# Two-layer network: delta-rule mixer, memory attention, dense FFN, pooling, routed experts

A Trainium2 kernel in raw Bass, and a series of changes to it. Each change is traced through the code, then its result is given.

Each engine has its own instruction stream in one block, and named semaphores order the streams. The sync engine streams dense weights through three `ring` slots and expert weights through seven, and reloads a slot only after a count shows its last reader is done. The expert loop makes `n_rounds * E` steps. In a step the tensor engine makes the up products in banks 0 to 3, transposes the hidden chunks through banks 4 and 5, and forms the down product in banks 6 and 7; the scalar engine applies `Silu` and copies results out, and the vector engine multiplies the halves and adds the combined result into `h`. A last `norm` produces `y`, which the pool engine stores.

## The inputs

The reference program's inputs, by name, type and shape:

~~~text
x_prompt: float32 [1, 256, 1024]
x_sample: float32 [8, 1, 1024]
state_dn: float32 [1, 8, 8, 128, 128]
state_dn_conv: float32 [1, 8, 3, 3072]
state_pool: float32 [1, 8, 15, 1024]
cache_mem_k: float32 [2, 8, 256, 4, 128]
cache_mem_v: float32 [2, 8, 256, 4, 128]
mem_prompt: float32 [1, 256, 1024]
a_norm1: float32 [1, 1024]
a_w_in: float32 [1, 1024, 4624]
a_conv_w: float32 [1, 4, 3072]
a_a_log: float32 [1, 8]
a_dt_bias: float32 [1, 8]
a_o_norm: float32 [1, 128]
a_w_out: float32 [1, 1536, 1024]
a_norm2: float32 [1, 1024]
a_ffn_wi: float32 [1, 1024, 5632]
a_ffn_wo: float32 [1, 2816, 1024]
b_norm1: float32 [1, 1024]
b_w_in: float32 [1, 1024, 1536]
b_pool_w: float32 [1, 4, 256, 256]
b_pool_scale: float32 [1, 1024]
b_w_out: float32 [1, 1536, 1024]
b_norm2: float32 [1, 1024]
b_router: float32 [1, 1024, 8]
b_moe_wi: float32 [1, 8, 1024, 7168]
b_moe_wo: float32 [1, 8, 3584, 1024]
m_norm: float32 [2, 1024]
m_w_k: float32 [2, 1024, 512]
m_w_v: float32 [2, 1024, 512]
final_norm: float32 [1024]
~~~

## The kernel

This version passes the check below. Parts that the changes do not touch are left out, as marked.

~~~python
from contextlib import ExitStack
import numpy as np
import concourse.bass as bass
from concourse import mybir
F32 = mybir.dt.float32
I32 = mybir.dt.int32
ALU = mybir.AluOpType
ACT = mybir.ActivationFunctionType
AX = mybir.AxisListType.X
P = 128
D = 1024
KD = D // P
SEQ, NS = 256, 8
T = SEQ + NS
H = 8
NCH = SEQ // P
CW = 4
CT = 24
PRE = CW - 1 + SEQ + CW * NS
ACTW = PRE - (CW - 1)
S0 = SEQ + CW - 1
XH = 4
NM = 256
MT = NM // P
BH = NS * XH
DBH = NS * H
FF = 2816
FT = FF // P
E = 8
FE = 3584
FCN = FE // 512
KE = FE // P
C = P
ROUNDS = -(-T // C)
PW = 15
PCOL = PW + SEQ + (PW + 1) * NS
EPS = 1e-6
SLOT = 4096
RING = 7
RING_A = 3
PERX = 21
NLVL = 7
DENSE = ([("a_in", i) for i in range(9)] + [("mkv", i) for i in range(4)]
         + [("kc0", i) for i in range(2)] + [("vc0", i) for i in range(2)]
         + [("state", i) for i in range(2)]
         + [("a_out", i) for i in range(4)] + [("wi", i) for i in range(11)]
         + [("wo", i) for i in range(8)] + [("b_in", i) for i in range(3)] + [("pool", 0)]
         + [("kc1", i) for i in range(2)] + [("vc1", i) for i in range(2)]
         + [("b_out", i) for i in range(4)])
ND = len(DENSE)
AT = {c: n for n, c in enumerate(DENSE)}
WIDTH = {"a_in": 4096, "mkv": 4096, "kc0": 4096, "vc0": 4096, "state": 4096, "a_out": 3072,
         "wi": 4096, "wo": FT * P, "b_in": 4096, "pool": 2048, "kc1": 4096, "vc1": 4096,
         "b_out": 3072}
assert ND % RING_A == 0
CIDENT, CTRI, CSTRI, CNEG, CLVL = 0, P, 2 * P, 3 * P, 4 * P
CIOTA = CLVL + NLVL * P
CTIE = CIOTA + P
CINV = CTIE + E * E
CN = CINV + 4 * 16
GA1, GA2, GB1, GB2, GFIN, GM0, GM1, GPS = (8 * i for i in range(8))
GON = 64
GTAP = 65
GALOG = GTAP + CT * CW
GDT = GALOG + H
GN = GDT + H
def build(nc, ins, outs):
    ctx = ExitStack()
    with ctx:
        def sb(name, n, dt=F32):
            return ctx.enter_context(nc.sbuf_tensor(name, [P, n], dt))
        def sem(name):
            return ctx.enter_context(nc.semaphore(name))
# ... lines 74 to 82 left out
        ubuf = sb("ubuf", KD * T)
        ring = sb("ring", RING * SLOT)
        GEN = 1056 + 3168 + 4 * 1024 + 648 + 8100
        gen = sb("gen", GEN)
        PP = [ctx.enter_context(nc.psum_tensor(f"PP{i}", [P, 1024], F32)) for i in range(4)]
        def bank(b):
            return PP[b // 2][:, (b % 2) * 512:(b % 2) * 512 + 512]
# ... lines 90 to 95 left out
        u = ubuf[:, :].rearrange("p (k t) -> p k t", k=KD)
        def cut(buf, at, n):
            return buf[:, at:at + n]
        arena = RING_A * SLOT
        pre = cut(ring, arena, CT * PRE).rearrange("p (m c) -> p m c", m=CT)
        act = cut(ring, arena + CT * PRE, CT * ACTW).rearrange("p (m c) -> p m c", m=CT)
        z = cut(ring, arena + CT * (PRE + ACTW), H * T).rearrange("p (m c) -> p m c", m=H)
        assert CT * (PRE + ACTW) + H * T <= (RING - RING_A) * SLOT
        hid = cut(ring, arena, FT * T).rearrange("p (m c) -> p m c", m=FT)
        DTb, MTb, MLb, Xb, PTb, Sb = (cut(ring, arena + 1024 * i, 1024) for i in range(6))
        cq = cut(gen, 0, XH * T).rearrange("p (m c) -> p m c", m=XH)
        cat = cut(gen, 1056, 12 * T).rearrange("p (m c) -> p m c", m=12)
# ... lines 108 to 110 left out
        SC = 8968
        SCN = GEN - SC
# ... lines 113 to 126 left out
        DS = SC + 4096
# ... lines 128 to 157 left out
        NSTX = (ROUNDS + 1) * E
# ... lines 159 to 179 left out
        def s(name):
            if name not in names:
                names[name] = sem(name)
            return names[name]
        block = ctx.enter_context(nc.Block())
        def read_by(n):
            kind, i = DENSE[n]
            return {"a_in": ("ain_mm", 4 * (i + 1)), "mkv": ("mkv_mm", 6 * (i // 2) + (4, 6)[i % 2]),
                    "kc0": ("cache_mm", i + 1), "vc0": ("cache_mm", i + 3), "state": ("state_mm", i + 1),
                    "a_out": ("aout_mm", 2 * (i + 1)), "wi": ("wi_mm", 2 * (i + 1)), "wo": ("wo_mm", i + 1),
                    "b_in": ("bin_mm", 4 * (i + 1)), "pool": ("pm_mm", 8),
                    "kc1": ("cache_mm", i + 5), "vc1": ("cache_mm", i + 7), "b_out": ("bout_mm", 2 * (i + 1))}[kind]
        def arrived(eng, n):
            eng.wait_ge(slot_loaded[n % RING_A], 16 * (n // RING_A + 1))
            return ring[:, (n % RING_A) * SLOT:(n % RING_A) * SLOT + WIDTH[DENSE[n][0]]]
        def moe_arrivals(c):
            slot = c % RING
            return slot, 16 * (ND // RING_A if slot < RING_A else 0) + 16 * (c // RING + 1)
        wi_e = ins["wi_e"].rearrange("e (k p) n -> e p k n", p=P)
        wo_e = ins["wo_e"].rearrange("e (k p) n -> e p k n", p=P)
        def expert_source(e, c):
            if c < 2 * FCN:
                at = (c % 2) * FE + (c // 2) * 512
                return wi_e[e, :, :, at:at + 512] if isinstance(e, int) else \
                    wi_e[bass.ds(e, 1), :, :, at:at + 512].rearrange("e p k n -> p (e k) n")
            kc = c - 2 * FCN
            return wo_e[e, :, 4 * kc:4 * kc + 4, :] if isinstance(e, int) else \
                wo_e[bass.ds(e, 1), :, 4 * kc:4 * kc + 4, :].rearrange("e p k n -> p (e k) n")
        def expert_slot(c):
            at = (c % RING) * SLOT
            n = 512 if c < 2 * FCN else 1024
            return ring[:, at:at + SLOT].rearrange("p (k n) -> p k n", n=n)
        def new_state(v, g):
            i, n = g // 8, AT["state", g // 8]
            at = (n % RING_A) * SLOT + (g % 8) * 512
            v.wait_ge(s("sd_outer"), g + 1)
            for x in range(4):
                sl = ring[:, at + x * P:at + (x + 1) * P]
                ins_ = v.scalar_tensor_tensor(out=sl, in0=sl, scalar=sgb[:, 4 * g + x:4 * g + x + 1],
                                              in1=bank(2 + g % 2)[:, x * P:(x + 1) * P], op0=ALU.mult, op1=ALU.add)
            ins_.then_inc(s("state_new"), 1)
        @block.sync
        def _(sp):
            def expert_read(c, st):
                if c < 0:
                    sp.wait_ge(s("down_mm"), st * FCN + (c + 1))
                elif c < 2 * FCN:
                    sp.wait_ge(s("up_mm"), st * (2 * FCN) + (c + 1))
                else:
                    sp.wait_ge(s("down_mm"), st * FCN + (c - 2 * FCN + 1))
            sp.dma_start(hbuf[:, :], ins["x"]).then_inc(s("x_loaded"), 16)
            sp.dma_start(gains[:, :], ins["gains"]).then_inc(s("gains_loaded"), 16)
            sp.dma_start(consts[:, :], ins["consts"]).then_inc(s("consts_loaded"), 16)
            sp.dma_start(wba[:, :], ins["wba"]).then_inc(s("wba_loaded"), 16)
            for n, (kind, i) in enumerate(DENSE):
                if n == 3:
                    sp.dma_start(memT, ins["mem"].rearrange("p (k t) -> p k t", k=KD)).then_inc(s("mem_loaded"), 16)
                    sp.dma_start(convio[:, 0:576], ins["convbuf"]).then_inc(s("convbuf_loaded"), 16)
                    sp.dma_start(router[:, :], ins["router"]).then_inc(s("router_loaded"), 16)
                if n >= RING_A:
                    name, count = read_by(n - RING_A)
                    sp.wait_ge(s(name), count)
                    if DENSE[n - RING_A][0] == "state":
                        sp.wait_ge(s(f"state_stored{DENSE[n - RING_A][1]}"), 16)
                at = (n % RING_A) * SLOT
                sp.dma_start(ring[:, at:at + WIDTH[kind]], ins[kind][i]).then_inc(slot_loaded[n % RING_A], 16)
            for c in range(PERX):
                if c < RING_A:
                    name, count = read_by(ND - RING_A + c)
                    sp.wait_ge(s(name), count)
                elif c < RING:
                    sp.wait_ge(s("wo_mm"), KD)
                else:
                    expert_read(c - RING, 0)
                sp.dma_start(expert_slot(c), expert_source(0, c)).then_inc(slot_loaded[c % RING], 16)
            def step(e, st):
                for c in range(PERX):
                    expert_read(c - RING, st)
                    sp.dma_start(expert_slot(c), expert_source(e, c)).then_inc(slot_loaded[c % RING], 16)
            with sp.Fori(1, E) as e:
                step(e, e)
            sp.wait_ge(s("steps_known"), 1)
            n_rounds = sp.value_load(nsteps_i[0:1, 0:1], min_val=1, max_val=ROUNDS)
            with sp.If(n_rounds > 1):
                with sp.Fori(1, n_rounds) as r:
                    with sp.Fori(0, E) as e:
                        step(e, r * E + e)
            sp.wait_ge(s("kv_stored"), 64)
            sp.wait_ge(s("S_stored"), 16)
            sp.wait_ge(s("state_stored0"), 16)
            sp.wait_ge(s("state_stored1"), 16)
            sp.wait_ge(s("outputs_stored"), 48)
        @block.gpsimd
        def _(pool):
            pool.memset(ones[:, :], 1.0).then_inc(s("ones_set"), 1)
            pool.memset(epsc[:, :], EPS).then_inc(s("ones_set"), 1)
            def store(dst, src):
                pool.dma_start(dst, src).then_inc(s("outputs_stored"), 16)
            pool.wait_ge(s("mem_kv"), 16)
            for l in range(2):
                pool.dma_start(outs["mk"][l], mk[l]).then_inc(s("kv_stored"), 16)
                pool.dma_start(outs["mv"][l], mv[l]).then_inc(s("kv_stored"), 16)
            pool.wait_ge(s("conv_state"), 2)
            store(outs["conv"], convio)
            pool.wait_ge(s("S_done"), 2)
            pool.dma_start(outs["S"], Sb).then_inc(s("S_stored"), 16)
            for i in range(2):
                pool.wait_ge(s("state_new"), 8 * (i + 1))
                at = (AT["state", i] % RING_A) * SLOT
                pool.dma_start(outs["state"][i], ring[:, at:at + SLOT]).then_inc(s(f"state_stored{i}"), 16)
            pool.wait_ge(s("norm_u"), 32)
            pool.dma_start(poolbuf, ins["poolbuf"]).then_inc(s("poolbuf_loaded"), 16)
            pool.wait_ge(s("pool_state"), 2)
            store(outs["pool"], pst)
            pool.wait_ge(s("norm_u"), 56)
            store(outs["y"], ubuf[:, :])
        @block.scalar
        def _(a):
            own = [0]
            def link(ins_):
                own[0] += 1
                ins_.then_inc(s("act_own"), 1)
                a.wait_ge(s("act_own"), own[0])
            def norm(i, src, n, ready, scale, eps_in=epsc, sqb=None, rtb=None):
                sqb = sq if sqb is None else sqb
                rtb = rt if rtb is None else rtb
                for k in range(KD):
                    ready(k)
                    a.activation(sqb[:, k * n:(k + 1) * n], src[:, k, :], ACT.Square).then_inc(s("norm_sq"), 1)
                a.wait_ge(s("norm_ss"), i + 1)
                a.activation(rtb[:, 0:n], bank(0)[:, 0:n], ACT.Sqrt, bias=epsc[:, 0:1], scale=scale)\
                    .then_inc(s("norm_rt"), 1)
            a.wait_ge(s("ones_set"), 2)
# ... lines 313 to 332 left out
            def silu_of(m):
                a.wait_ge(s("conv_done"), m + 1)
                a.activation(act[:, m, :], act[:, m, :], ACT.Silu).then_inc(s("conv_silu"), 1)
            for t in range(36):
# ... lines 337 to 341 left out
                elif t < 32:
                    a.activation(z[:, t - CT, :], src[:, 0:T], ACT.Silu).then_inc(s("ain_out"), 1)
                else:
                    a.activation(cq[:, t - 32, :], src[:, 0:T], ACT.Copy).then_inc(s("ain_out"), 1)
                if 8 <= t < 32:
# ... lines 347 to 437 left out
            for t in range(12):
                a.wait_ge(s("bin_mm"), t + 1)
                if t < 8:
                    a.activation(pin[:, t, PW:PW + SEQ], bank(t % 8)[:, 0:SEQ], ACT.Copy)
                    a.activation(psm_in[:, t, :, PW], bank(t % 8)[:, SEQ:T], ACT.Copy).then_inc(s("bin_out"), 1)
                else:
                    a.activation(cq[:, t - 8, :], bank(t % 8)[:, 0:T], ACT.Copy).then_inc(s("bin_out"), 1)
            for t in range(8):
# ... lines 446 to 449 left out
                    .then_inc(s("pm_cat"), 1)
            attention(1)
            norm(4, h, T, lambda k: a.wait_ge(s("bout_h"), k + 1), 1.0 / D, sqb=fsq, rtb=frt)
            a.wait_ge(s("outputs_stored"), 32)
            for t in range(3):
                n = P if t < 2 else NS
                a.wait_ge(s("xt_mm"), t + 1)
                a.activation(xtok[0:n, t, :], PP[1 + t][0:n, :], ACT.Copy).then_inc(s("xt_out"), 1)
            a.wait_ge(s("rt_mm"), 1)
            a.wait_ge(s("rout_zero"), 1)
            a.activation(rout[:, 0:16], bank(0)[:, 0:16], ACT.Copy).then_inc(s("rt_out"), 1)
            a.activation(rout[0:NS, 16:24], bank(0)[0:NS, 16:24], ACT.Copy).then_inc(s("rt_out"), 1)
            a.wait_ge(s("rt_sub"), 1)
            a.activation(rr[1], rr[1], ACT.Exp).then_inc(s("rt_exp"), 1)
            a.wait_ge(s("gat_mm"), 1)
            a.activation(xs, PP[1][:, :].rearrange("p (k c) -> p k c", k=KD), ACT.Copy).then_inc(s("xs_ready"), 1)
            a.wait_ge(s("steps_known"), 1)
            n_rounds = a.value_load(nsteps_i[0:1, 0:1], min_val=1, max_val=ROUNDS)
            with a.Fori(0, n_rounds * E) as st:
                for f in range(FCN):
                    a.wait_ge(s("up_mm"), st * (2 * FCN) + (2 * f + 1))
                    if f >= 2:
                        a.wait_ge(s("up_h"), st * FCN + (f - 1))
                    a.activation(esil[f % 2], bank(2 * (f % 2))[:, :], ACT.Silu).then_inc(s("up_sil"), 1)
                    if f >= 1:
                        a.wait_ge(s("ht_mm"), st * FCN + f)
                        a.activation(hT[:, 4 * f - 4:4 * f, :], bank(4 + (f - 1) % 2).rearrange("p (k c) -> p k c", c=C),
                                     ACT.Copy).then_inc(s("ht_out"), 1)
                a.wait_ge(s("ht_mm"), st * FCN + FCN)
                a.activation(hT[:, 4 * FCN - 4:4 * FCN, :], bank(4 + (FCN - 1) % 2).rearrange("p (k c) -> p k c", c=C),
                             ACT.Copy).then_inc(s("ht_out"), 1)
                a.wait_ge(s("gat_mm"), st + 2)
                a.activation(xs, PP[1][:, :].rearrange("p (k c) -> p k c", k=KD), ACT.Copy).then_inc(s("xs_ready"), 1)
                a.wait_ge(s("down_mm"), st * FCN + FCN)
                a.activation(yslot, PP[3][:, :], ACT.Copy).then_inc(s("y_out"), 1)
            a.wait_ge(s("comb_h"), n_rounds * E * KD + 1)
            norm(5, h, T, lambda k: None, 1.0 / D, sqb=fsq, rtb=frt)
        @block.vector
        def _(v):
            own = [0]
            def link(ins_):
                own[0] += 1
                ins_.then_inc(s("dve_own"), 1)
                v.wait_ge(s("dve_own"), own[0])
            def norm(i, src, n, dsts, rtb=None, rsb=None):
                rtb = rt if rtb is None else rtb
                rsb = rs if rsb is None else rsb
                v.wait_ge(s("norm_rt"), i + 1)
                v.reciprocal(rsb[:, 0:n], rtb[:, 0:n]).then_inc(s("norm_rs"), 1)
                v.wait_ge(s("norm_rs"), i + 1)
                for dst, g in dsts:
                    for k in range(KD):
                        v.scalar_tensor_tensor(out=dst[:, k, :], in0=src[:, k, :], scalar=gains[:, g + k:g + k + 1],
                                               in1=rsb[:, 0:n], op0=ALU.mult, op1=ALU.mult).then_inc(s("norm_u"), 1)
            v.memset(gba, 0.0).then_inc(s("gba_zero"), 1)
            v.wait_ge(s("gains_loaded"), 16)
            v.wait_ge(s("consts_loaded"), 16)
            v.memset(pre[:, :, 0:CW - 1], 0.0).then_inc(s("pre_zero"), 1)
            norm(0, h, T, [(u, GA1)])
# ... lines 509 to 528 left out
            for g in range(CT // 4):
                v.wait_ge(s("ain_out"), 4 * g + 4)
                for j in range(CW):
                    for m in range(4 * g, 4 * g + 4):
                        tap = gains[:, GTAP + m * CW + j:GTAP + m * CW + j + 1]
                        if j:
                            v.wait_ge(s("conv_tap"), 12 * g + 4 * (j - 1) + m - 4 * g + 1)
                        ins_ = v.tensor_scalar(act[:, m, :], pre[:, m, 0:ACTW], tap, None, ALU.mult) if j == 0 else \
                            v.scalar_tensor_tensor(out=act[:, m, :], in0=pre[:, m, j:j + ACTW], scalar=tap,
                                                   in1=act[:, m, :], op0=ALU.mult, op1=ALU.add)
                        ins_.then_inc(s("conv_tap") if j < CW - 1 else s("conv_done"), 1)
            cio = convio.rearrange("p (m c) -> p m c", m=CT)
            smp = pre[:, :, CW - 1 + SEQ:PRE].rearrange("p m (b j) -> p m b j", j=CW)
# ... lines 542 to 545 left out
            for g in range(4):
                v.wait_ge(s("l2_rt"), 2 * g + 2)
                link(v.reciprocal(rsq, rsq))
                sl = act[:, 4 * g:4 * g + 4, :].rearrange("p m c -> p (m c)")
                v.scalar_tensor_tensor(out=sl, in0=sl, scalar=P ** -0.5 if g < 2 else 1.0, in1=rsq,
                                       op0=ALU.mult, op1=ALU.mult).then_inc(s("l2_done"), 1)
            v.wait_ge(s("coef_mm"), 1)
# ... lines 553 to 581 left out
            def per_head(c, coef):
                return coef[:, c * H:(c + 1) * H].unsqueeze(2).to_broadcast([P, H, P])
            def heads(b):
                return b.rearrange("p (m c) -> p m c", m=H)
            for c in range(NCH):
# ... lines 587 to 626 left out
                if c == 0:
                    v.tensor_copy(Sb, PP[3][:, :]).then_inc(s("S_done"), 1)
                else:
                    v.wait_ge(s("S_done"), 1)
                    v.wait_ge(s("dl_o"), c + 1)
                    link(v.tensor_tensor(heads(Sb), heads(Sb), per_head(c, ceGl), ALU.mult))
                    v.tensor_tensor(Sb, Sb, PP[3][:, :], ALU.add).then_inc(s("S_done"), 1)
            def cols64(m0):
                return act[:, m0:m0 + H, S0:S0 + CW * (NS - 1) + 1:CW].rearrange("p x b -> p b x")
            def as_bx(b):
                return b.rearrange("p (b x) -> p b x", x=H)
# ... lines 638 to 673 left out
            def residual(name, b):
                for t in range(KD):
                    v.wait_ge(s(f"{name}_mm"), t + 1)
                    v.tensor_tensor(h[:, t, :], h[:, t, :], bank(t)[:, 0:T], ALU.add).then_inc(s(f"{name}_h"), 1)
# ... lines 678 to 703 left out
            for g in range(4):
# ... lines 705 to 707 left out
                if g % 2 == 0:
                    dst, frm = psm, pin
                else:
                    dst, frm = pin, psm
                if g == 0:
# ... lines 713 to 724 left out
                ins_ = v.tensor_tensor(pd[:, m0:m0 + 2, 0:16], fx, u[:, m0:m0 + 2, 0:16], ALU.subtract)
                link(ins_) if g < 3 else ins_.then_inc(s("pool_d"), 1)
            attention(1)
            residual("bout", 0)
# ... lines 729 to 756 left out
            link(v.tensor_copy(pos, bank(0)[:, 0:24]))
            link(v.tensor_copy(cnt8[:, 0:8], bank(0)[:, 24:32]))
            link(v.tensor_scalar(rr[6], sel, 1e4, -1e4, ALU.mult, ALU.add))
            link(v.tensor_tensor(pos, pos, rr[6], ALU.add))
            for r in range(ROUNDS + 1):
                v.tensor_scalar(posx[:, r * E:(r + 1) * E, :].rearrange("p e t -> p t e"),
                                pos.rearrange("p (t e) -> p t e", t=3), -float(r * C), None, ALU.add)
                link(v.tensor_copy(gatex[:, r * E:(r + 1) * E, :].rearrange("p e t -> p t e"),
                                   gat.rearrange("p (t e) -> p t e", t=3)))
            link(v.reduce_max(cnt8[:, 8:9], cnt8[:, 0:8], AX))
            link(v.memset(cnt8[:, 9:10], 1.0))
            for r in range(1, ROUNDS):
                link(v.scalar_tensor_tensor(out=cnt8[:, 9:10], in0=cnt8[:, 8:9], scalar=float(r * C), in1=cnt8[:, 9:10],
                                            op0=ALU.is_gt, op1=ALU.add))
            v.tensor_copy(nsteps_i[:, :], cnt8[:, 9:10]).then_inc(s("steps_known"), 1)
            def dispatch(dst, at):
                for t in range(3):
                    n = P if t < 2 else NS
                    v.tensor_scalar(dst[0:n, t, :], iota[0:n, :], posx[0:n, at, t:t + 1] if isinstance(at, int) else
                                    posx[0:n, bass.ds(at, 1), t:t + 1].rearrange("p a b -> p (a b)"), None, ALU.is_equal)\
                        .then_inc(s("disp"), 1)
            v.wait_ge(s("steps_known"), 1)
            dispatch(disp[0], 0)
            v.sem_inc(s("comb_h"), 1)
            n_rounds = v.value_load(nsteps_i[0:1, 0:1], min_val=1, max_val=ROUNDS)
            with v.Fori(0, n_rounds * E) as st:
                v.wait_ge(s("disp"), st * 3 + 3)
                for t in range(3):
                    n = P if t < 2 else NS
                    v.tensor_scalar(dispg[0:n, t, :], disp[0][0:n, t, :],
                                    gatex[0:n, bass.ds(st, 1), t:t + 1].rearrange("p a b -> p (a b)"), None, ALU.mult)\
                        .then_inc(s("dispg"), 1)
                v.wait_ge(s("gat_mm"), st + 1)
                v.wait_ge(s("dispg"), st * 3 + 3)
                dispatch(disp[0], st + 1)
                for f in range(FCN):
                    v.wait_ge(s("up_sil"), st * FCN + (f + 1))
                    v.wait_ge(s("up_mm"), st * (2 * FCN) + (2 * f + 2))
                    if f >= 2:
                        v.wait_ge(s("ht_mm"), st * FCN + (f - 1))
                    v.tensor_tensor(hslot[f % 2], esil[f % 2], bank(2 * (f % 2) + 1)[:, :], ALU.mult).then_inc(s("up_h"), 1)
                v.wait_ge(s("cmb_tr"), st + 1)
                v.tensor_copy(comb, bank(5)[:, 0:T]).then_inc(s("comb_out"), 1)
                for t in range(KD):
                    v.wait_ge(s("cmb_mm"), st * KD + (t + 1))
                    v.tensor_tensor(h[:, t, :], h[:, t, :], bank(t % 4)[:, 0:T], ALU.add).then_inc(s("comb_h"), 1)
            norm(5, h, T, [(u, GFIN)], rtb=frt, rsb=frs)
        @block.tensor
        def _(t_):
            pe = t_
            def norm(i, n, sqb=None):
                sqb = sq if sqb is None else sqb
                pe.wait_ge(s("ones_set"), 1)
                for k in range(KD):
                    pe.wait_ge(s("norm_sq"), KD * i + k + 1)
                    mm = pe.matmul(bank(0)[:, 0:n], ones[:, :], sqb[:, k * n:(k + 1) * n], start=(k == 0), stop=(k == KD - 1))
                mm.then_inc(s("norm_ss"), 1)
# ... lines 814 to 817 left out
            for t in range(3):
                n = P if t < 2 else NS
                for k in range(KD):
                    mm = pe.matmul(bank(1)[0:n, 16 * t:16 * t + 16], u[:, k, t * P:t * P + n], wb[:, k, :],
# ... lines 822 to 866 left out
            def attention(l, first, last):
# ... lines 868 to 885 left out
                for n in range(BH):
                    b, x = n // XH, n % XH
                    w = arrived(pe, AT[kd, n // 16]) if n % 16 == 0 else w
                    for m in range(MT):
                        mm = pe.matmul(bank(0)[:, m * BH + n:m * BH + n + 1],
# ... lines 891 to 903 left out
                for n in range(BH):
                    b, x = n // XH, n % XH
                    w = arrived(pe, AT[vd, b // 4]) if n % 16 == 0 else w
                    for m in range(MT):
                        at = ((b % 4) * MT + m) * 512 + x * P
                        mm = pe.matmul(bank(3)[:, n:n + 1], w[:, at:at + P], PT32[:, m * BH + n:m * BH + n + 1],
                                       start=(m == 0), stop=(m == MT - 1))
                    if n % 16 == 15:
# ... lines 912 to 915 left out
            for c in range(NCH):
# ... lines 917 to 971 left out
                R = vtok
                if c:
# ... lines 974 to 978 left out
                    R = Xb
# ... lines 980 to 998 left out
            for i in range(2):
                w = arrived(pe, AT["state", i])
                for n in range(32 * i, 32 * i + 32):
                    mm = pe.matmul(bank(0)[:, 2 * n:2 * n + 2], w[:, (n % 32) * P:(n % 32 + 1) * P], kq[:, n, :],
# ... lines 1003 to 1020 left out
            def project(kind, name, nk, per, src, free):
                for t in range(KD):
                    w = arrived(pe, AT[kind, t // per]).rearrange("p (k c) -> p k c", k=nk)
                    free(t)
                    for k in range(nk):
                        mm = pe.matmul(bank(t)[:, 0:T], w[:, k, (t % per) * P:(t % per + 1) * P], src[:, k, :],
                                       start=(k == 0), stop=(k == nk - 1))
                    mm.then_inc(s(f"{name}_mm"), 1)
# ... lines 1029 to 1056 left out
            pe.wait_ge(s("pool_d"), 1)
            w = arrived(pe, AT["pool", 0]).rearrange("p (g k c) -> p g k c", g=4, k=2)
            for t in range(8):
                for k in range(2):
# ... lines 1061 to 1072 left out
            for t in range(3):
                n = P if t < 2 else NS
                for k in range(KD):
                    mm = pe.matmul(bank(0)[0:n, E * t:E * t + E], u[:, k, t * P:t * P + n], rw[:, k, :],
                                   start=(k == 0), stop=(k == KD - 1))
            mm.then_inc(s("rt_mm"), 1)
            for t in range(3):
                n = P if t < 2 else NS
                for k in range(KD):
                    mm = pe.transpose(PP[1 + t][0:n, k * P:(k + 1) * P], u[:, k, t * P:t * P + n], ident)
# ... lines 1083 to 1089 left out
            pe.matmul(bank(0)[:, 16:24], ones[:, :], sel[:, 0:8], start=False, stop=False)
            pe.matmul(bank(0)[:, 16:24], ones[:, :], sel[:, 8:16], start=False, stop=True)
            pe.matmul(bank(0)[:, 24:32], ones[:, :], sel[:, 0:8], start=True, stop=False)
            pe.matmul(bank(0)[:, 24:32], ones[:, :], sel[:, 8:16], start=False, stop=False)
            pe.matmul(bank(0)[:, 24:32], ones[0:NS, :], sel[0:NS, 16:24], start=False, stop=True).then_inc(s("pos_mm"), 1)
            def gather():
                for k in range(KD):
                    for t in range(3):
                        n = P if t < 2 else NS
                        mm = pe.matmul(PP[1][:, k * C:(k + 1) * C], xtok[0:n, t, k * P:(k + 1) * P], disp[0][0:n, t, :],
                                       start=(t == 0), stop=(t == 2))
                mm.then_inc(s("gat_mm"), 1)
            pe.wait_ge(s("xt_out"), 3)
            pe.wait_ge(s("disp"), 3)
            gather()
            pe.wait_ge(s("steps_known"), 1)
            n_rounds = pe.value_load(nsteps_i[0:1, 0:1], min_val=1, max_val=ROUNDS)
            with pe.Fori(0, n_rounds * E) as st:
                def chunk(c):
                    slot, n = moe_arrivals(c)
                    pe.wait_ge(slot_loaded[slot], st * (16 * (PERX // RING)) + n)
                    return expert_slot(c)
                pe.wait_ge(s("xs_ready"), st + 1)
                pe.wait_ge(s("comb_h"), st * KD + 1)
                def turn(f):
                    pe.wait_ge(s("up_h"), st * FCN + (f + 1))
                    if f >= 2:
                        pe.wait_ge(s("ht_out"), st * FCN + (f - 1))
                    for x in range(4):
                        mm = pe.transpose(bank(4 + f % 2)[:, x * C:(x + 1) * C], hslot[f % 2][:, x * P:(x + 1) * P], ident)
                    mm.then_inc(s("ht_mm"), 1)
                for f in range(FCN):
                    if f >= 2:
                        pe.wait_ge(s("up_h"), st * FCN + (f - 1))
                    for g in range(2):
                        w = chunk(2 * f + g)
                        for k in range(KD):
                            mm = pe.matmul(bank(2 * (f % 2) + g), xs[:, k, :], w[:, k, :], start=(k == 0), stop=(k == KD - 1))
                        mm.then_inc(s("up_mm"), 1)
                    if f >= 1:
                        turn(f - 1)
                pe.wait_ge(s("disp"), st * 3 + 6)
                pe.wait_ge(s("up_h"), st * FCN + (FCN - 1))
                gather()
                turn(FCN - 1)
                pe.wait_ge(s("dispg"), st * 3 + 3)
                pe.wait_ge(s("ht_out"), st * FCN + (FCN - 1))
                for t in range(3):
                    n = P if t < 2 else NS
                    mm = pe.transpose(bank(5)[:, t * P:t * P + n], dispg[0:n, t, :], ident[0:n, 0:n])
                mm.then_inc(s("cmb_tr"), 1)
                pe.wait_ge(s("ht_out"), st * FCN + FCN)
                for kc in range(FCN):
                    w = chunk(2 * FCN + kc)
                    for k in range(4 * kc, 4 * kc + 4):
                        for g in range(2):
                            mm = pe.matmul(bank(6 + g), hT[:, k, :], w[:, k - 4 * kc, g * 512:(g + 1) * 512],
                                           start=(k == 0), stop=(k == KE - 1))
                    mm.then_inc(s("down_mm"), 1)
                pe.wait_ge(s("comb_out"), st + 1)
                pe.wait_ge(s("xs_ready"), st + 2)
                pe.wait_ge(s("up_h"), st * FCN + FCN)
                pe.wait_ge(s("y_out"), st + 1)
                for t in range(KD):
                    if t >= 4:
                        pe.wait_ge(s("comb_h"), st * KD + (t - 2))
                    pe.matmul(bank(t % 4)[:, 0:T], yslot[:, t * P:(t + 1) * P], comb, start=True, stop=True)\
                        .then_inc(s("cmb_mm"), 1)
            pe.wait_ge(s("comb_h"), n_rounds * E * KD + 1)
            norm(5, T, sqb=fsq)
def kernel(**inputs):
    import concourse.bacc as bacc
    from concourse.bass_utils import run_bass_kernel_spmd
    f = {k: np.asarray(v) for k, v in inputs.items()}
    def fm(x):
        t, d = x.shape
        return x.T.reshape(d // P, P, t).transpose(1, 0, 2).reshape(P, -1)
    def tiles(w, per):
        k, n = w.shape
        return w.reshape(k // P, P, n // per, per).transpose(2, 1, 0, 3).reshape(n // per, P, -1)
    def col(g):
        return g.reshape(-1, P).T
    def rows(g):
        return np.broadcast_to(g.reshape(1, -1), (P, g.size))
    w_in = f["a_w_in"][0]
    split = CT * P + H * P
    ff = f["a_ffn_wi"][0]
    ffa = ff.reshape(KD, P, 2, FT // 2, 256).transpose(3, 1, 0, 2, 4).reshape(FT // 2, P, -1)
    kc = f["cache_mem_k"]
    vc = f["cache_mem_v"]
    i = np.arange(P)
    J, I = i[:, None], i[None, :]
# ... lines 1182 to 1192 left out
    arrays = {
# ... lines 1194 to 1202 left out
        "mkv": np.concatenate([tiles(f[n][l], 512) for l in range(2) for n in ("m_w_k", "m_w_v")]),
        "state": f["state_dn"][0].reshape(2, 32, P, P).transpose(0, 2, 1, 3).reshape(2, P, -1),
        "a_out": tiles(f["a_w_out"][0], 256),
        "wi": ffa,
        "wo": tiles(f["a_ffn_wo"][0], P),
        "b_in": tiles(f["b_w_in"][0], 512),
        "pool": f["b_pool_w"].reshape(1, 4, 2, P, 256).transpose(0, 3, 1, 2, 4).reshape(1, P, -1),
        "b_out": tiles(f["b_w_out"][0], 256),
        "wi_e": f["b_moe_wi"][0],
        "wo_e": f["b_moe_wo"][0],
    }
    for l in range(2):
        arrays[f"kc{l}"] = kc[l].reshape(2, 4, NM, XH, P).transpose(0, 4, 1, 3, 2).reshape(2, P, -1)
        arrays[f"vc{l}"] = vc[l].reshape(2, 4, MT, P, XH * P).transpose(0, 3, 1, 2, 4).reshape(2, P, -1)
    shapes = {"y": (P, KD * T), "S": (P, 1024), "conv": (P, 648), "pool": (P, 8 * 135), "mk": (2, P, 1024),
              "mv": (2, P, 1024), "state": (2, P, SLOT)}
    nc = bacc.Bacc("TRN2", target_bir_lowering=False, num_devices=1)
    ins = {}
    sent = {}
    for name, a in arrays.items():
        a = np.ascontiguousarray(a)
        sent[f"in_{name}"] = a
        ins[name] = nc.dram_tensor(f"in_{name}", a.shape, F32, kind="ExternalInput").ap()
    outs = {n: nc.dram_tensor(f"out_{n}", sh, F32, kind="ExternalOutput").ap() for n, sh in shapes.items()}
    build(nc, ins, outs)
    r = run_bass_kernel_spmd(nc, [sent], core_ids=[0])
    o = {n: r.results[0][f"out_{n}"] for n in shapes}
    y = o["y"].reshape(P, KD, T).transpose(2, 1, 0).reshape(T, D)
    S = o["S"].reshape(P, H, P).transpose(1, 0, 2)[None, None]
    cv = o["conv"].reshape(P, CT, 27).transpose(2, 1, 0).reshape(27, CT * P)
    pl = o["pool"].reshape(P, KD, 135).transpose(2, 1, 0).reshape(135, D)
    mk = o["mk"].reshape(2, P, XH, NM).transpose(0, 3, 2, 1)[:, None]
    mv = o["mv"].reshape(2, P, MT, XH, P).transpose(0, 2, 1, 3, 4).reshape(2, 1, NM, XH, P)
    st = o["state"].reshape(2, P, 32, P).transpose(0, 2, 1, 3).reshape(1, NS, H, P, P)
    c = np.ascontiguousarray
    return (c(y[None, :SEQ]), c(y[SEQ:, None]), c(S), c(cv[None, None, :3]), c(pl[None, None, :PW]), c(mk), c(mv), c(st),
            c(cv[3:].reshape(1, NS, CW - 1, CT * P)), c(pl[PW:].reshape(1, NS, PW, D)))
~~~

## The check

Each version is built for the chip and then run in the instruction-level simulator with its race detector on. The run must end, and the outputs must be finite and agree with the reference within bounds. A version can fail by a data race (a PSUM bank conflict among them), a semaphore race, a deadlock, NaN or inf, wrong values, a read of memory that it has not written, or a refusal by the build. The simulator fills memory that was never written with NaN and refuses most reads of bytes that still belong to an earlier tile.

## Change 1, to the kernel above

~~~diff
--- before.py
+++ after.py
@@ -777,7 +777,6 @@
                         .then_inc(s("disp"), 1)
             v.wait_ge(s("steps_known"), 1)
             dispatch(disp[0], 0)
-            v.sem_inc(s("comb_h"), 1)
             n_rounds = v.value_load(nsteps_i[0:1, 0:1], min_val=1, max_val=ROUNDS)
             with v.Fori(0, n_rounds * E) as st:
                 v.wait_ge(s("disp"), st * 3 + 3)
~~~

The change deletes the vector engine's single `sem_inc` of `comb_h` before its expert loop and leaves every wait on `comb_h` as printed. Two things are to be checked: whether `comb_h` can reach `st * KD + 1` at the tensor engine's wait that opens each step, and whether `comb_h` reaches `n_rounds * E * KD + 1` for both waits ahead of the final `norm`.

At the top of each step the tensor engine runs `pe.wait_ge(s("comb_h"), st * KD + 1)`, which asks for 1 when `st` is 0. The printed increments left on `comb_h` belong to the vector engine's adds into `h[:, t, :]`, at the end of a step. In step 0 that engine first stands at `v.wait_ge(s("up_sil"), st * FCN + (f + 1))`, asking for 1. The scalar engine's first `up_sil` follows its wait for `up_mm` at 1, and the first `up_mm` is carried by a matmul behind the tensor engine's `comb_h` wait.

All three counts are 0, so tensor waits for vector, vector for scalar and scalar for tensor. The sync engine stops as well: chunk 7 reuses slot 0 and needs `up_mm` at 1.

For the closing waits, 8 adds a step over `n_rounds * E` steps give `n_rounds` times 64, and both waits ask for one more. That is a second shortfall, but step 0 never opens, so neither wait is reached.

Verdict: it deadlocks.

Result: the version deadlocked.

~~~text
DeadlockException: Deadlock detected!
simulate(): machine quiescent with 6 timeline(s) still parked — deadlock:
  Core 0: DVE waits for ACT, ACT waits for PE, PE waits for DVE.
  The program has branches, so an instruction said to be still to come may never run.
  Core 0: DVE is stuck at I-5598 (FusedRegOps, just before kernel.py:796): up_sil (Sem208) is 0 and must be >= 1. ACT I-1285 (Activation, kernel.py:473) would add 1, but ACT is stuck at it; 6 more instructions would add to it.
  Core 0: ACT is stuck at I-1285 (Activation, kernel.py:473): up_mm (Sem126) is 0 and must be >= 1. PE I-5177 (Matmult, kernel.py:1126) would add 1, but comes 8 instructions after I-5604, where PE is stuck; 13 more instructions would add to it.
[cut]
~~~

## Change 2, to the kernel above

~~~diff
--- before.py
+++ after.py
@@ -482,7 +482,7 @@
                 a.activation(xs, PP[1][:, :].rearrange("p (k c) -> p k c", k=KD), ACT.Copy).then_inc(s("xs_ready"), 1)
                 a.wait_ge(s("down_mm"), st * FCN + FCN)
                 a.activation(yslot, PP[3][:, :], ACT.Copy).then_inc(s("y_out"), 1)
-            a.wait_ge(s("comb_h"), n_rounds * E * KD + 1)
+            a.wait_ge(s("comb_h"), n_rounds * E * KD)
             norm(5, h, T, lambda k: None, 1.0 / D, sqb=fsq, rtb=frt)
         @block.vector
         def _(v):
@@ -777,7 +777,6 @@
                         .then_inc(s("disp"), 1)
             v.wait_ge(s("steps_known"), 1)
             dispatch(disp[0], 0)
-            v.sem_inc(s("comb_h"), 1)
             n_rounds = v.value_load(nsteps_i[0:1, 0:1], min_val=1, max_val=ROUNDS)
             with v.Fori(0, n_rounds * E) as st:
                 v.wait_ge(s("disp"), st * 3 + 3)
@@ -1110,11 +1109,14 @@
                     pe.wait_ge(slot_loaded[slot], st * (16 * (PERX // RING)) + n)
                     return expert_slot(c)
                 pe.wait_ge(s("xs_ready"), st + 1)
-                pe.wait_ge(s("comb_h"), st * KD + 1)
+                pe.wait_ge(s("comb_h"), st * KD)
                 def turn(f):
                     pe.wait_ge(s("up_h"), st * FCN + (f + 1))
                     if f >= 2:
                         pe.wait_ge(s("ht_out"), st * FCN + (f - 1))
+                    else:
+                        pe.wait_ge(s("ht_out"), st * FCN)
+                        pe.wait_ge(s("comb_out"), st)
                     for x in range(4):
                         mm = pe.transpose(bank(4 + f % 2)[:, x * C:(x + 1) * C], hslot[f % 2][:, x * P:(x + 1) * P], ident)
                     mm.then_inc(s("ht_mm"), 1)
@@ -1138,6 +1140,7 @@
                     n = P if t < 2 else NS
                     mm = pe.transpose(bank(5)[:, t * P:t * P + n], dispg[0:n, t, :], ident[0:n, 0:n])
                 mm.then_inc(s("cmb_tr"), 1)
+                pe.wait_ge(s("y_out"), st)
                 pe.wait_ge(s("ht_out"), st * FCN + FCN)
                 for kc in range(FCN):
                     w = chunk(2 * FCN + kc)
@@ -1152,10 +1155,10 @@
                 pe.wait_ge(s("y_out"), st + 1)
                 for t in range(KD):
                     if t >= 4:
-                        pe.wait_ge(s("comb_h"), st * KD + (t - 2))
+                        pe.wait_ge(s("comb_h"), st * KD + (t - 3))
                     pe.matmul(bank(t % 4)[:, 0:T], yslot[:, t * P:(t + 1) * P], comb, start=True, stop=True)\
                         .then_inc(s("cmb_mm"), 1)
-            pe.wait_ge(s("comb_h"), n_rounds * E * KD + 1)
+            pe.wait_ge(s("comb_h"), n_rounds * E * KD)
             norm(5, T, sqb=fsq)
 def kernel(**inputs):
     import concourse.bacc as bacc
~~~

The change drops the initial increment of `comb_h`, lowers its waits by one, and adds tensor-engine waits on `ht_out`, `comb_out` and `y_out`. Two things are to be checked: whether `st * KD + (t - 3)` on `comb_h` guarantees that `bank(t % 4)` has been read before its rewrite, and whether the added waits ask only for counts reachable at that point of each step.

Each step makes eight vector adds into `h[:, t, :]`, each reading `bank(t % 4)` and raising `comb_h` by one. For `t` of 4 to 7 the tensor engine waits for `st * KD` plus 1 to 4. The Trainium skill (PSUM — Partial Sum Buffer) states that VectorE's queue is strict FIFO and that an increment attached to an engine instruction fires on completion. So count `8 * st + 1` means the add of `t` 0 has read `bank(0)`, and plus 4 means the add of `t` 3 has read `bank(3)`. The opening wait at `st * KD` covers all eight adds of every earlier step, and the closing waits ask for 64 per round, the exact total. In step 0 the opening wait asks for 0, and `pe.wait_ge(s("steps_known"), 1)` ahead of the loop already orders the vector engine's copies out of `bank(0)` before the first up matmul.

A step raises `ht_out` seven times, and `comb_out` and `y_out` once each. In step `st - 1` the tensor engine has already waited for `ht_out` at `7 * st`, and for `comb_out` and `y_out` at `st` before its combine matmuls. The added waits ask for these same counts in step `st`, and for 0 in step 0, so each is met on arrival.

Verdict: it passes the check.

Result: the version passed the check.

## Change 3, on top of change 2

~~~diff
--- before.py
+++ after.py
@@ -470,6 +470,8 @@
                     a.wait_ge(s("up_mm"), st * (2 * FCN) + (2 * f + 1))
                     if f >= 2:
                         a.wait_ge(s("up_h"), st * FCN + (f - 1))
+                    else:
+                        a.wait_ge(s("up_h"), st * FCN)
                     a.activation(esil[f % 2], bank(2 * (f % 2))[:, :], ACT.Silu).then_inc(s("up_sil"), 1)
                     if f >= 1:
                         a.wait_ge(s("ht_mm"), st * FCN + f)
~~~

The change makes the scalar engine wait for `up_h` at `st * FCN` before each of the first two `Silu` writes of a step. Two things are to be checked: whether `up_h` can reach `st * FCN` without any `up_sil` of the current step, and whether the previous step's last reads of both `esil` buffers are complete before they are rewritten.

The vector engine raises `up_h` once per multiply, `FCN` or 7 times a step, so steps 0 to `st - 1` supply `7 * st`. A multiply of an earlier step `r` waits for `up_sil` at `7 * r + f + 1`, which is no more than `7 * st`. All of those increments come from `Silu` instructions ahead of the new wait on the scalar engine. The first `Silu` of step `st` would be number `7 * st + 1`, so the wait does not need the instruction it holds. In step 0 it asks for 0.

In a step, `esil[1]` is last read by the multiply of chunk 5 and `esil[0]` by that of chunk 6. They carry `up_h` numbers `7 * st - 1` and `7 * st` at the end of step `st - 1`. By the Trainium skill (PSUM — Partial Sum Buffer), such an increment fires on completion and VectorE's queue is strict FIFO, so `up_h` at `7 * st` means both reads are done. From chunk 2 on, the wait for `st * FCN + (f - 1)` covers the multiply of chunk `f - 2`, the previous reader of the same buffer.

Verdict: it passes the check.

Result: the version passed the check.

## Change 4, on top of change 3

~~~diff
--- before.py
+++ after.py
@@ -1142,7 +1142,6 @@
                     n = P if t < 2 else NS
                     mm = pe.transpose(bank(5)[:, t * P:t * P + n], dispg[0:n, t, :], ident[0:n, 0:n])
                 mm.then_inc(s("cmb_tr"), 1)
-                pe.wait_ge(s("y_out"), st)
                 pe.wait_ge(s("ht_out"), st * FCN + FCN)
                 for kc in range(FCN):
                     w = chunk(2 * FCN + kc)
~~~

The change removes the tensor engine's wait for `y_out` at `st` ahead of the down matmuls. Two things are to be checked: whether the previous step's copy from `PP[3]` into `yslot` is ordered before the down matmuls rewrite `bank(6)` and `bank(7)`, and whether the `xtok` copy out of `PP[3]` is complete before the first step's down matmuls.

`bank(6)` and `bank(7)` are the two halves of `PP[3]`. In step `st - 1` the scalar engine's `a.activation(yslot, PP[3][:, :], ACT.Copy)` reads them and brings `y_out` to `st`. Ahead of that step's combine matmuls the tensor engine runs `pe.wait_ge(s("y_out"), st + 1)`, which with that step's index asks for `st`. The down matmuls of step `st` come later in the same stream. The removed line asked for that same count, so the read of `PP[3]` stays ordered before its rewrite.

Before the loop the `xtok` copies read `PP[1 + t]` for `t` of 0 to 2, so the last one reads `PP[3]`. Each of the three raises `xt_out` by one. The tensor engine runs `pe.wait_ge(s("xt_out"), 3)` before its first `gather()`, which stands ahead of the loop. Three increments are exactly the total of the three copies, so the third is complete before step 0 writes `bank(6)` or `bank(7)`. The removed line asked for 0 in step 0 and ordered nothing there.

Verdict: it passes the check.

Result: the version passed the check.
